# A change to a kernel

A Trainium2 kernel in raw Bass. Each change is traced through the code before it is run; then its result is given, and at the end why.

## The inputs

From the reference program:

~~~python
D_MODEL = 1024
BATCH = 1
SEQ = 1024
DEPTH = 2
CTX_LEN = 256
GRID_W = 64
N_MIXERS = 3
EPS = 1e-6
CONV_WIDTH = 31
HEAD_DIM = 64
N_Q_HEADS = D_MODEL // HEAD_DIM
N_KV_HEADS = N_Q_HEADS // 4
Q_PER_KV = N_Q_HEADS // N_KV_HEADS
WINDOW = 128
ATTN_BLOCK = 128
ROPE_BASE = 10000.0
GMLP_CHUNK = 128
GMLP_WIDTH = 2 * D_MODEL
GMLP_GROUP_DIM = 128
GMLP_GROUPS = GMLP_WIDTH // GMLP_GROUP_DIM
FFN_DIM = 2816
FFN_CONV_WIDTH = 3
kernel_name = "hybrid_interleaved_conv_swa_gmlp_dit"
_drawn_inputs = setup_inputs
def setup_inputs(seed: int = 0) -> dict:
    key = jax.random.key(seed)
    keys = jax.random.split(key, 32)
    ks = [keys[i] for i in range(32)]
    counter = [0]
    def nrm(shape, s):
        k = ks[counter[0]]
        counter[0] += 1
        return jax.random.normal(k, shape, jnp.float32) * s
    D = D_MODEL
    n_a = len(range(0, DEPTH, N_MIXERS))
    n_b = len(range(1, DEPTH, N_MIXERS))
    n_c = len(range(2, DEPTH, N_MIXERS))
    qkv_dim = (N_Q_HEADS + 2 * N_KV_HEADS) * HEAD_DIM
    return {
        "x": nrm((BATCH, SEQ, D), 1.0),
        "c": nrm((BATCH, D), 1.0),
        "ctx": nrm((BATCH, CTX_LEN, D), 1.0),
        "c_ctx": nrm((D,), 1.0),
        "ada_w": nrm((DEPTH, D, 6 * D), 0.5 * D ** -0.5),
        "ada_b": nrm((DEPTH, 6 * D), 0.02),
        "norm_g": 1.0 + nrm((DEPTH, 4, D), 0.02),
        "ffn_w_up": nrm((DEPTH, D, 2 * FFN_DIM), D ** -0.5),
        "ffn_conv_w": nrm((DEPTH, FFN_CONV_WIDTH, 2 * FFN_DIM), FFN_CONV_WIDTH ** -0.5),
        "ffn_conv_b": nrm((DEPTH, 2 * FFN_DIM), 0.02),
        "ffn_w_down": nrm((DEPTH, FFN_DIM, D), FFN_DIM ** -0.5),
        "cm_w_in": nrm((n_a, D, 2 * D), D ** -0.5),
        "cm_b_in": nrm((n_a, 2 * D), 0.02),
        "cm_dw_w": nrm((n_a, CONV_WIDTH, D), CONV_WIDTH ** -0.5),
        "cm_dw_b": nrm((n_a, D), 0.02),
        "cm_ln_g": 1.0 + nrm((n_a, D), 0.02),
        "cm_ln_b": nrm((n_a, D), 0.02),
        "cm_w_out": nrm((n_a, D, D), D ** -0.5),
        "cm_b_out": nrm((n_a, D), 0.02),
        "attn_w_qkv": nrm((n_b, D, qkv_dim), D ** -0.5),
        "attn_sink": nrm((n_b, N_Q_HEADS), 0.5),
        "attn_w_o": nrm((n_b, N_Q_HEADS * HEAD_DIM, D), D ** -0.5),
        "gm_w_in": nrm((n_c, D, 2 * GMLP_WIDTH), D ** -0.5),
        "gm_b_in": nrm((n_c, 2 * GMLP_WIDTH), 0.02),
        "gm_ln_g": 1.0 + nrm((n_c, GMLP_WIDTH), 0.02),
        "gm_ln_b": nrm((n_c, GMLP_WIDTH), 0.02),
        "gm_w_s": nrm((n_c, GMLP_GROUPS, GMLP_CHUNK, GMLP_CHUNK), GMLP_CHUNK ** -0.5),
        "gm_b_s": 1.0 + nrm((n_c, GMLP_GROUPS, GMLP_CHUNK), 0.02),
        "gm_w_out": nrm((n_c, GMLP_WIDTH, D), GMLP_WIDTH ** -0.5),
    }
def setup_inputs(seed=0):
    import zlib
    import numpy as np
    out = dict(_drawn_inputs(seed))
    spreads = {}
    factors = {'norm_g': 3.151,
     'ffn_conv_b': 5.347,
     'cm_b_in': 7.487,
     'cm_dw_b': 4.276,
     'cm_ln_g': 7.075,
     'cm_ln_b': 7.895,
     'cm_b_out': 4.562,
     'attn_sink': 64.0}
    for name, (base, spread) in spreads.items():
        noise = np.random.default_rng([zlib.crc32(name.encode()), seed]).standard_normal(out[name].shape)
        drawn = base * np.exp(spread * noise) if base else spread * noise
        out[name] = __import__('jax').numpy.asarray(drawn.astype(out[name].dtype))
    for name, factor in factors.items():
        out[name] = (out[name] * factor).astype(out[name].dtype)
    return out
~~~

## The kernel

This version passes the check below. Parts that the changes do not touch are left out, as marked.

~~~python
from contextlib import ExitStack
import numpy as np
import concourse.bass as bass
from concourse import mybir
ALU = mybir.AluOpType
ACT = mybir.ActivationFunctionType
F32 = mybir.dt.float32
F32R = mybir.dt.float32r
BF16 = mybir.dt.bfloat16
AX_X = mybir.AxisListType.X
ds = bass.ds
P = 128
D = 1024
KT = D // P
LAT, CTX = 1024, 256
TOK = LAT + CTX
FFN = 2816
FT = FFN // P
CW = 31
PAD = CW // 2
N_EVEN, N_ODD = CW // 2 + 2, CW // 2
HD = 64
NQ, NKV = 16, 4
QPK = NQ // NKV
BLK = 128
NB = LAT // BLK
NEG = -1e30
EPS = 1e-6
GROUPS = [[(0, 5), (5, 5), (10, 5), (15, 7)], [(0, 8), (8, 7), (15, 7)]]
N_MOD = 48
ADA_FIRST = 8
ADA_A, ADA_B = (2, 2, 2, 3, 3, 3, 3, 3), (3, 3, 3, 3, 3, 2, 1, 1)
GA, MIX, HALF, MIX1 = 660, 644, 640, 516
GB, MIXB = TOK - GA, TOK - MIX
ZA = PAD + MIX + PAD
ZB0 = MIX - PAD
ZC = LAT - ZB0 + PAD
ZB = ZC + CTX + PAD
CB = ZC + CTX - PAD
LAG = 5
AHEAD = 7
N_GROUPS = NB * NKV
N_HEADS = N_GROUPS * QPK
CONV_A = (20, 16, 21, 16, 14, 21, 21, 17)
CONV_B = (22, 22, 22, 22, 23, 9, 10, 14)
VEC = {}
def _vec_layout():
    at = 0
    for name, n in (("ada_b0", 48), ("ada_b1", 48), ("norm_g", 64), ("cmb_in", 16), ("dw_w", 8 * CW), ("dw_b", 8),
                    ("ln_g", 8), ("ln_b", 8), ("b_out", 8), ("cond", 16), ("sink", 16),
                    ("cw0", 4 * 2 * FT), ("cw1", 4 * 2 * FT), ("pick", 2)):
        VEC[name] = (at, n)
        at += n
    return at
NV = _vec_layout()
def ffn_pairs(layer):
    return [n for _, nf in GROUPS[layer] for n in (nf, 4)]
def stream_units():
    at, out = 0, {}
    for name, n in (("glu", 16), ("cm_out", 8), ("ffn0", 2 * sum(ffn_pairs(0))), ("qkv", 12), ("w_o", 8),
                    ("ffn1", 2 * sum(ffn_pairs(1)))):
        out[name] = at
        at += n
    return out, at
UNIT_AT, N_UNITS = stream_units()
def plan():
    glu_a, glu_b = dict(t0=0, n=GA), dict(t0=GA, n=GB)
    mix_a, mix_b = dict(t0=0, n=MIX), dict(t0=MIX, n=MIXB)
    A, B = dict(t0=0, n=HALF), dict(t0=HALF, n=HALF)
# ... lines 70 to 100 left out
    last = dict(kind="last", layer=1, which=1, chunk=B1, y="y4", sq=88, sums=77, updates=40, scaled=24)
# ... lines 102 to 124 left out
                    u = dict(kind=kind, tile=at_unit % 2 if at_unit < 4 else at_unit - 4, roped=chunk["t0"] < LAT and kind != "v",
                             r=at["r"], k=at["k"], v=at["v"], free=released[n % 2], t0=chunk["t0"], w=chunk["n"],
                             fresh=x["pres"][part]["n"] if n == 0 else None)
# ... lines 128 to 140 left out
    tiles = []
# ... lines 142 to 151 left out
def backbone(nc, xT, wstream, adastream, vec, consts, bconsts, rope, out):
    ph, n_pairs, pair_tiles = plan()
    assert len(pair_tiles) == n_pairs
    with ExitStack() as ctx:
        at = [(nc.sbuf_base + 31) // 32 * 32]
        def take(nbytes):
            a = at[0]
            at[0] += (nbytes + 31) // 32 * 32
            assert at[0] <= nc.sbuf_usable_end, at[0]
            return a
        def sb(name, shape, dt, offset):
            return nc.alloc_sbuf_tensor_at(name, shape, dt, offset=offset)
# ... lines 164 to 176 left out
        zA = sb("zA", [P, KT, ZA], F32, rZA)
# ... lines 178 to 185 left out
        T = sb("T", [P, KT, GA], F32, rT)
# ... lines 187 to 208 left out
        wide = {"zA": zA, "zB": zB, "T": T, "y4": sb("y4", [P, KT, 516], F32, rB),
                "t4": sb("t4", [P, KT, 516], F32, rB + KT * 516 * 4),
                "yA": sb("yA", [P, KT, MIX1], F32, rB), "yB": sb("yB", [P, KT, LAT - MIX1], F32, rB + KT * MIX1 * 4),
                "qB": qh[1], "o32": o32}
# ... lines 213 to 219 left out
        def wide_ap(name, w):
            if name == "T" and w == GB:
                return t_gb[:]
            return wide[name][:, :, 0:w]
# ... lines 224 to 227 left out
        mod = [sb(f"mod{l}", [P, 2, 48], F32, take(384)) for l in range(2)]
# ... lines 229 to 234 left out
        PS = ctx.enter_context(nc.psum_tensor("PS", [P, 8, 512], F32))
        def sem(name):
            return ctx.enter_context(nc.semaphore(name))
# ... lines 238 to 247 left out
        norm_step = sem("norm_step")
        squared, summed, y_scaled, h_updated = sem("squared"), sem("summed"), sem("y_scaled"), sem("h_updated")
        in_normed, in_modulated, in_hi, in_lo = sem("in_normed"), sem("in_modulated"), sem("in_hi"), sem("in_lo")
# ... lines 251 to 265 left out
        def above_zero(value):
            return not isinstance(value, int) or value > 0
        def repeat(eng, n, body):
            body(0)
            if n > 1:
                with eng.Fori(1, n) as i:
                    body(i)
        def repeat_or_unroll(eng, n, body, unroll):
            if unroll:
                for i in range(n):
                    body(i)
            else:
                repeat(eng, n, body)
        def first_of(i):
            return isinstance(i, int) and i == 0
        def tiles_of_pair(q):
            return pair_tiles[q] if isinstance(q, int) else KT
        def col(name, n):
            return vec_sb[:, ds(VEC[name][0] + n, 1)]
        def two(ap2, w):
            return ap2.rearrange("p (a b) -> p a b", a=2)
        def n_parts(w):
            return 1 if w <= 512 else 2
        def parted(ap2, w):
            return ap2.rearrange("p (a b) -> p a b", a=n_parts(w))
        def slot(j, w):
            a = n_parts(w)
            return PS[:, 2 * j:2 * j + a, 0:w // a]
        def ada_sums(tile, n):
            l = tile // N_MOD
            return PS[:, 5 - l, 416 + 2 * (tile - N_MOD * l):416 + 2 * (tile - N_MOD * l + n)]
        def misc(w, bank=4):
            return PS[:, bank:bank + 2, 0:w // 2]
        def segments(t0, w):
            out = []
            if t0 < LAT:
                out.append((0, min(w, LAT - t0), 0))
            if t0 + w > LAT:
                out.append((max(0, LAT - t0), min(w, t0 + w - LAT), 1))
            return out
        def wide_rms(ap, w):
            return ap.unsqueeze(1).to_broadcast([P, KT, w])
        def two_rms(w):
            return rms[:, 0:w].unsqueeze(1).to_broadcast([P, 2, w])
        def conv_out(k):
            return zA[:, k, 0:MIX] if k < KT else zB[:, k - KT, 0:MIXB]
        def ring(x, k):
            if x["y"] == "zA":
                return t_mix[:, k]
            if x["y"] == "yA":
                return sq_wo[:, k % 4]
            if x["y"] == "y4":
                return wide["t4"][:, k, 0:512]
            return acc[:, k % 2, 0:x.get("w", x["chunk"]["n"])]
        def ring_free(x, k):
            slots = dict(zA=8, zB=2, yA=4, yB=2, y4=8)[x["y"]]
            return max(1, k - slots) if k >= slots else 0
        def h_total(x):
            return t_wo[:, 7] if x["y"] == "yA" else cg[:, 0:HALF]
        def pre1_tiles(x, m):
            return (qh[1] if x["chunk"]["t0"] < LAT else o_low)[:, 2 * m:2 * m + 2]
        def pre1_ring(x, k):
            return qh[1][:, k] if x["chunk"]["t0"] < LAT else qh[1][:, 4 + k // 2, k % 2 * CTX:(k % 2 + 1) * CTX]
        def pre1_total(x):
            return ug[:, 0:x["chunk"]["n"]]
        def join_tiles(x, m):
            if x["y"] == "zA":
                return t_mix[:, 2 * m:2 * m + 2]
            if x["y"] == "yA":
                return t_wo[:, 2 * m:2 * m + 2]
            return (cgv if m % 2 == 0 else acc)[:, :, 0:HALF]
        def attn_keys(n):
            window = [b for b in (n - 1, n, n + 1) if 0 <= b < NB]
            masks = {2 + i: (mask_left if b < n else mask_right) for i, b in enumerate(window) if b != n}
            return [LAT // BLK, LAT // BLK + 1] + window, masks
        def cuts_by(n):
            return max(4, min(3 * n + 7, n + 13, N_HEADS))
        def o_tiles_of(g):
            return o_out[g // 16][:, 2 * (g % 4):2 * (g % 4) + 2, g % 16 // 4 * BLK:(g % 16 // 4 + 1) * BLK]
# ... lines 345 to 358 left out
                    def load(i, q0=q0, at=UNIT_AT[name] + 2 * first):
                        q = q0 + i
                        for j in range(2):
                            if above_zero(2 * q + j - 1):
                                sp.wait_ge(lo_ready, 2 * q + j - 1)
                            sp.dma_start(raw[:, j], wstream[at + 2 * i + j]).then_inc(loaded[j], 16)
# ... lines 365 to 372 left out
        def _(pool):
            nc.gpsimd.memset(silu_c[:], 0.0)
            nc.gpsimd.memset(eps_t[:], EPS).then_inc(eps_set, 1)
            pool.wait_ge(ada_used, ADA_FIRST)
            nc.gpsimd.memset(zA[:, :, 0:PAD], 0.0)
            nc.gpsimd.memset(zB[:, :, ZC - PAD:ZC], 0.0)
            nc.gpsimd.memset(zB[:, :, ZB - PAD:ZB], 0.0).then_inc(pad_set, 1)
# ... lines 380 to 396 left out
        def _(act):
            A = nc.scalar.activation
            def split(q, j):
                if isinstance(q, int) and q >= n_pairs:
                    return
                act.wait_ge(loaded[j], 16 * q + 16)
                if above_zero(2 * q + j - 1):
                    act.wait_ge(unit_done, 2 * q + j - 1)
                nt = tiles_of_pair(q)
                A(w_hi[:, j, 0:nt], raw[:, j, 0:nt], ACT.Copy).then_inc(hi_ready, 1)
            def ada_row_out(g):
                act.wait_ge(ada_used, g + 1)
                if above_zero(g - 1):
                    act.wait_ge(ada_turned, g - 1)
                A(ada_row[:, g % 2], PS[:, 6 + g % 2, 0:2 * P], ACT.Copy).then_inc(row_ready, 1)
            def squares(x, src, t):
                if above_zero(x["s"]):
                    act.wait_ge(norm_step, x["s"])
                if above_zero(x["n"]):
                    act.wait_ge(in_lo, 4 * x["n"])
                A(t, src, ACT.Square).then_inc(norm_step, 1)
            def root(s, w, bank=4):
                act.wait_ge(norm_step, s)
                A(two(rms[:, 0:w], w), misc(w, bank), ACT.Sqrt, bias=eps_t[:]).then_inc(norm_step, 1)
            def chunk_of(x):
                return x["chunk"]["t0"], x.get("w", x["chunk"]["n"])
            def pre_squares(x):
                t0, w = chunk_of(x)
                t, hs = wide_ap(x["t"], w), h[:, :, t0:t0 + w]
                if x["layer"] == 0 and x["which"] == 0:
                    act.wait_ge(h_loaded[t0 > 0], 16)
                squares(x, hs, t)
            def modulate(n, m, tiles, layer, which, t0):
                w = tiles.shape[2]
                act.wait_ge(in_normed, 4 * n + m + 1)
                if m == 0:
                    act.wait_ge(mod_ready, 6 if layer else 2 + 2 * which)
                for k in range(2):
                    for o, width, cnd in segments(t0, w):
                        md = mod[layer][:, cnd, 24 * which:24 * which + 24]
                        f = 2 * m + k
                        last = A(tiles[:, k, o:o + width], tiles[:, k, o:o + width], ACT.Identity,
                                 scale=md[:, 8 + f:9 + f], bias=md[:, f:f + 1])
                last.then_inc(in_modulated, 1)
            def high_part(n, m, tiles):
                act.wait_ge(in_modulated, 4 * n + m + 1)
                A(a_hi[:, 2 * m:2 * m + 2, 0:tiles.shape[2]], tiles, ACT.Copy).then_inc(in_hi, 1)
            def pre_tiles(x, m, last_reader):
                t0, w = chunk_of(x)
                tiles = wide_ap(x["t"], w)[:, 2 * m:2 * m + 2]
                modulate(x["n"], m, tiles, x["layer"], x["which"], t0)
                if m == 0 and above_zero(2 * last_reader):
                    act.wait_ge(unit_done, 2 * last_reader)
                high_part(x["n"], m, tiles)
            def post_squares(x):
                w = x["chunk"]["n"]
                if "after_ffn" in x:
                    act.wait_ge(y_added, x["d"])
                else:
                    act.wait_ge(evacuated, 2 * x["q"])
                squares(x, wide_ap(x["y"], w), wide_ap(x["t"], w))
            def store(x):
                t0, w = chunk_of(x)
                act.wait_ge(norm_step, x["s"] + 9)
                act.dma_start(out[:, :, t0:t0 + w], h[:, :, t0:t0 + w]).then_inc(stored, 16)
            def pre1_square(x, k, updates):
                t0, w = x["chunk"]["t0"], x["chunk"]["n"]
                act.wait_ge(h_updated, updates + k + 1)
                A(pre1_ring(x, k), h[:, k, t0:t0 + w], ACT.Square).then_inc(squared, 1)
            def h_square(x, k):
                act.wait_ge(h_updated, x["updates"] + k + 1)
                act.wait_ge(summed, x["sums"] + 7 + ring_free(x, k))
                A(ring(x, k)[:, 0:x["w"]], h[:, k, x["t0"]:x["t0"] + x["w"]], ACT.Square).then_inc(squared, 1)
            def ln_silu(x, m):
                act.wait_ge(in_normed, 4 * x["n"] + m + 1)
                for k in (2 * m, 2 * m + 1):
                    last = A(zB[:, k, 0:MIXB], zB[:, k, 0:MIXB], ACT.Silu, scale=col("ln_g", k), bias=col("ln_b", k))
                last.then_inc(in_modulated, 1)
            def y_square(x, k):
                if above_zero(ring_free(x, k)):
                    act.wait_ge(summed, x["sums"] + ring_free(x, k))
                w = x["chunk"]["n"]
                A(ring(x, k)[:, 0:w], wide[x["y"]][:, k, 0:w], ACT.Square).then_inc(squared, 1)
            def cm_units(x):
                q0, w = x["q"], x["chunk"]["n"]
                for v in range(KT):
                    q, j = q0 + v // 2, v % 2
                    if v:
                        split(q + j, 1 - j)
                    act.wait_ge(unit_done, 2 * q + j + 1)
                    y = wide[x["y"]][:, v, 0:w]
                    A(parted(y, w), slot(j, w), ACT.Identity, bias=col("b_out", v)).then_inc(evacuated, 1)
                    act.wait_ge(evacuated, 2 * q + j + 1)
                    y_square(x, v)
# ... lines 491 to 494 left out
            for x in ph:
# ... lines 496 to 524 left out
                if kind == "glu":
                    w, host = ch["n"], x["host"]
                    n = host["n"]
                    for i in range(8):
# ... lines 529 to 533 left out
                        if host["kind"] == "pre" and i == 3:
                            root(host["s"] + 5, GB)
                        if host["kind"] == "ln" and i == 6:
                            act.wait_ge(norm_step, host["s"] + 6)
                            A(t_mix[:], zA[:, :, 0:MIX], ACT.Square).then_inc(norm_step, 1)
                        if host["kind"] == "ln" and i == 7:
                            root(host["s"] + 11, MIX)
                        if g:
                            act.wait_ge(glu_done, g)
                        act.wait_ge(unit_done, 2 * q + 1)
                        A(parted(ug[:, 0:w], w), slot(0, w), ACT.Identity, bias=col("cmb_in", i)).then_inc(evacuated, 1)
                        split(q + 1, 0)
                        ada_row_out(ga)
                        if host["kind"] == "ln" and i == 7:
                            for m in range(4):
                                act.wait_ge(in_normed, 4 * n + m + 1)
                                for k in (2 * m, 2 * m + 1):
                                    last = A(t_mix[:, k], zA[:, k, 0:MIX], ACT.Silu, scale=col("ln_g", k), bias=col("ln_b", k))
                                last.then_inc(in_modulated, 1)
                        act.wait_ge(unit_done, 2 * q + 2)
                        tiles = t_gb if host["kind"] == "pre" else t_mix
                        if i == 7:
                            for m in range(2):
                                high_part(n, m, tiles[:, 2 * m:2 * m + 2])
                        A(parted(uv[:, 0:w], w), slot(1, w), ACT.Sigmoid, bias=col("cmb_in", 8 + i)).then_inc(evacuated, 1)
                        if i == 7:
                            for m in range(2, 4):
                                high_part(n, m, tiles[:, 2 * m:2 * m + 2])
                        split(q + 1, 1)
                        if rows > 1:
                            ada_row_out(ga + 1)
                        if host["kind"] == "pre" and i == 0:
                            pre_squares(host)
                        if host["kind"] == "pre" and i in (5, 6):
                            for m in range(2 * (i - 5), 2 * (i - 4)):
                                modulate(n, m, t_gb[:, 2 * m:2 * m + 2], 0, 0, GA)
                if kind == "cm":
                    cm_units(x)
                if kind == "join":
                    root(s + 1, MIX, 2)
                    for k in range(KT):
                        h_square(x, k)
                    root(s + 4, MIX, 2)
                    for m in range(4):
                        tiles = join_tiles(x, m)
                        modulate(x["n"], m, tiles, 0, 1, x["t0"])
                        high_part(x["n"], m, tiles)
                        if m == 1:
                            split(q0, 1)
                if kind == "wo":
                    act.wait_ge(o_stored, N_GROUPS)
                    for m in range(4):
                        two_m = slice(2 * m, 2 * m + 2)
                        A(a_hi[:, two_m, 0:512], o32[:, two_m], ACT.Copy)
                        A(a_hi[:, two_m, 512:MIX1], qh[0][:, two_m, 0:MIX1 - 512], ACT.Copy).then_inc(o_hi_ready, 1)
                        if m == 0:
                            split(q0, 1)
                    for v in range(2 * KT):
                        q, j, u = q0 + v // 2, v % 2, v % KT
                        if v:
                            split(q + j, 1 - j)
                        w, y = (MIX1, "yA") if v < KT else (LAT - MIX1, "yB")
                        if v == KT:
                            root(s + 1, MIX1)
                        if v == KT + 6:
                            root(s + 4, MIX1)
                        if v == KT + 7:
                            act.wait_ge(unit_done, 2 * q0 + KT)
                            for m in range(2):
                                modulate(x["n"], m, join_tiles(x, m), 1, 1, 0)
                                high_part(x["n"], m, join_tiles(x, m))
                        act.wait_ge(unit_done, 2 * q + j + 1)
                        A(parted(wide[y][:, u, 0:w], w), slot(j, w), ACT.Copy).then_inc(evacuated, 1)
                        if v < KT:
                            act.wait_ge(evacuated, 2 * q + j + 1)
                            y_square(x, v)
                        if v < 4:
                            A(ob_hi[:, 2 * v:2 * v + 2], qh[0][:, 2 * v:2 * v + 2, MIX1 - 512:512], ACT.Copy).then_inc(o_hi_ready, 1)
                        if KT < v < KT + 5:
                            h_square(x, 2 * u - 2)
                            h_square(x, 2 * u - 1)
                    split(q0 + 8, 1)
                    for m in range(2, 4):
                        modulate(x["n"], m, join_tiles(x, m), 1, 1, 0)
                        high_part(x["n"], m, join_tiles(x, m))
                if kind == "ffn":
                    w, n_out, l = x["w"], ch["n"], x["layer"]
                    groups = GROUPS[l]
                    end = len(groups) - 1
                    z_hi = z_parts[l][0]
                    q, p, d = x["q"], x["p"], x["d"]
# ... lines 625 to 627 left out
                    for gi, (f0, nf) in enumerate(groups):
                        def zh(p, i):
                            act.wait_ge(prod_done, p + 1)
                            A(z_hi[:, ds(i, 1), 0:n_out], cv[:, 0:n_out].unsqueeze(1), ACT.Copy).then_inc(zh_done, 1)
                        def first_tap(dst, j, f):
                            return A(parted(dst[:, 0:w], w), slot(j, w), ACT.Identity, scale=col(f"cw{l}", f * 4 + 1),
                                     bias=col(f"cw{l}", f * 4 + 3))
                        def up(i, q=q, p=p, d=d, f0=f0, gi=gi):
# ... lines 636 to 673 left out
                            if tail and gi == end and i in (5, 6):
                                for m in range(2 * (i - 5), 2 * (i - 4)):
                                    modulate(tail["n"], m, wide_ap(tail["t"], tail["w"])[:, 2 * m:2 * m + 2], tail["layer"],
                                             tail["which"], tail["chunk"]["t0"])
                            if ln and gi == end:
# ... lines 679 to 749 left out
                        if join and gi == end:
                            act.wait_ge(unit_done, 2 * x["inner"]["q"] + 8)
                            for m in range(4):
                                tiles = join_tiles(join, m)
                                modulate(join["n"], m, tiles, 0, 1, HALF)
                                high_part(join["n"], m, tiles)
                                if m == 1:
                                    split(q, 1)
                if kind == "qkv":
                    post, (pre_a1, pre_b1, pre_c1) = x["post"], x["pres"]
                    def key_or_value_out(u, at_unit):
                        j, t0, w, g = at_unit % 2, u["t0"], u["w"], 2 * u["tile"]
                        if u["kind"] == "k":
                            if u["roped"]:
# ... lines 764 to 770 left out
                        if u["kind"] == "v":
                            act.wait_ge(v_turned, u["v"] + 1)
                            A(v_sb[:, t0 // BLK:(t0 + w) // BLK, u["tile"] * P:(u["tile"] + 1) * P],
                              PS[:, 6 + j, 0:w].rearrange("p (a b) -> p a b", b=P), ACT.Copy).then_inc(v_stored, 1)
                    for t in range(30):
# ... lines 776 to 788 left out
                        if t in (9, 10):
                            for m in range(2 * (t - 9), 2 * (t - 8)):
                                modulate(pre_b1["n"], m, pre1_tiles(pre_b1, m), 1, 0, 512)
                        if t in (14, 15):
                            act.wait_ge(in_lo, 4 * pre_b1["n"] + 4)
# ... lines 794 to 797 left out
                        if t in (21, 22):
                            for m in range(2 * (t - 21), 2 * (t - 20)):
                                modulate(pre_c1["n"], m, pre1_tiles(pre_c1, m), 1, 0, LAT)
                        if t >= 2:
                            key_or_value_out(x["list"][t - 2], t - 2)
# ... lines 803 to 864 left out
        def _(dve):
            TT, TS, STT = nc.vector.tensor_tensor, nc.vector.tensor_scalar, nc.vector.scalar_tensor_tensor
            conv_at = [0]
            def split(q, j):
                if isinstance(q, int) and q >= n_pairs:
                    return
                dve.wait_ge(hi_ready, 2 * q + j + 1)
                nt = tiles_of_pair(q)
                TT(w_lo[:, j, 0:nt], raw[:, j, 0:nt], w_hi[:, j, 0:nt].bitcast(F32), ALU.subtract).then_inc(lo_ready, 1)
            def conv_tap(k, t):
                m, z = (MIX, zA[:, k]) if k < KT else (CB, zB[:, k - KT])
                even, odd, out_k = acc[:, 0, 0:m], acc[:, 1, 0:m], conv_out(k)
                if t < CW:
                    src, tap = z[:, t:t + m], col("dw_w", k % KT * CW + t)
                if t == 0:
                    dve.wait_ge(glu_done, k + 1)
                    if k:
                        dve.wait_ge(dw_even, N_EVEN * k)
                    TS(even, src, tap, col("dw_b", k % KT), ALU.mult, ALU.add).then_inc(dw_even, 1)
                elif t == 1:
                    TS(odd, src, tap, 0.0, ALU.mult, ALU.add).then_inc(dw_odd, 1)
                elif t == CW:
                    dve.wait_ge(dw_even, N_EVEN * k + N_EVEN - 1)
                    dve.wait_ge(dw_odd, N_ODD * k + N_ODD)
                    if k >= KT:
                        TT(out_k[:, 0:LAT - MIX], even[:, 0:LAT - MIX], odd[:, 0:LAT - MIX], ALU.add)
                        out_k, even, odd = out_k[:, LAT - MIX:MIXB], even[:, CB - CTX:CB], odd[:, CB - CTX:CB]
                    TT(out_k, even, odd, ALU.add).then_inc(dw_even, 1)
                elif t % 2 == 0:
                    dve.wait_ge(dw_even, N_EVEN * k + t // 2)
                    STT(even, src, tap, even, ALU.mult, ALU.add).then_inc(dw_even, 1)
                else:
                    dve.wait_ge(dw_odd, N_ODD * k + t // 2)
                    STT(odd, src, tap, odd, ALU.mult, ALU.add).then_inc(dw_odd, 1)
            def conv(n):
                for op in range(conv_at[0], min(conv_at[0] + n, 2 * KT * (CW + 1))):
                    conv_tap(op // (CW + 1), op % (CW + 1))
                    conv_at[0] = op + 1
            def sum_tiles(s, t):
                for i, n in enumerate((4, 2, 1)):
                    dve.wait_ge(norm_step, s + i)
                    TT(t[:, 0:n], t[:, 0:n], t[:, n:2 * n], ALU.add).then_inc(norm_step, 1)
            def invert(s, w):
                dve.wait_ge(norm_step, s)
                nc.vector.reciprocal(rms[:, 0:w], rms[:, 0:w]).then_inc(norm_step, 1)
            def modulation(l, f0, f1, used, ready):
                at_b, at_g = VEC[f"ada_b{l}"][0], VEC["norm_g"][0] + 32 * l
                dve.wait_ge(ada_turned, used)
                for cnd in range(2):
                    sums = ada_sums(N_MOD * l + f0, f1 - f0).rearrange("p (f a) -> p a f", a=2)[:, cnd, :]
                    last = TT(mod[l][:, cnd, f0:f1], sums, vec_sb[:, at_b + f0:at_b + f1], ALU.add)
                last.then_inc(mod_ready, 1)
                dve.wait_ge(mod_ready, ready + 1)
                for cnd in range(2):
                    for which in range(2):
                        m = mod[l][:, cnd, 24 * which:24 * which + 24]
                        g = at_g + 16 * which
                        if f0 <= 24 * which + 8 < f1:
                            last = STT(m[:, 8:16], m[:, 8:16], 1.0, vec_sb[:, g:g + 8], ALU.add, ALU.mult)
                        if f0 <= 24 * which + 16 < f1:
                            last = TT(m[:, 16:24], m[:, 16:24], vec_sb[:, g + 8:g + 16], ALU.mult)
                last.then_inc(mod_ready, 1)
                dve.wait_ge(mod_ready, ready + 2)
            def pre_normed(x, m):
                t0, w = x["chunk"]["t0"], x["w"]
                dve.wait_ge(norm_step, x["s"] + 7)
                TT(wide_ap(x["t"], w)[:, 2 * m:2 * m + 2], h[:, 2 * m:2 * m + 2, t0:t0 + w], two_rms(w), ALU.mult).then_inc(in_normed, 1)
            def modulate_next(x, m):
                dve.wait_ge(in_modulated, 4 * x["n"] + m)
                for k in (2 * m, 2 * m + 1):
                    for o, width, cnd in segments(x["chunk"]["t0"], x["w"]):
                        tile = wide_ap(x["t"], x["w"])[:, k, o:o + width]
                        last = TS(tile, tile, mod[0][:, cnd, 8 + k:9 + k], mod[0][:, cnd, k:k + 1], ALU.mult, ALU.add)
                last.then_inc(in_modulated, 1)
            def remainder(n, m, tiles):
                w = tiles.shape[2]
                dve.wait_ge(in_hi, 4 * n + m + 1)
                TT(a_lo[:, 2 * m:2 * m + 2, 0:w], tiles, a_hi[:, 2 * m:2 * m + 2, 0:w].bitcast(F32), ALU.subtract).then_inc(in_lo, 1)
            def pre_remainder(x, m):
                remainder(x["n"], m, wide_ap(x["t"], x["w"])[:, 2 * m:2 * m + 2])
            def post_scale(x):
                w = x["chunk"]["n"]
                y = wide_ap(x["y"], w)
                dve.wait_ge(norm_step, x["s"] + 7)
                TT(y, y, wide_rms(rms[:, 0:w], w), ALU.mult).then_inc(norm_step, 1)
            def post_update(x, first, last_k):
                t0, w = x["chunk"]["t0"], x["chunk"]["n"]
                y = wide_ap(x["y"], w)
                dve.wait_ge(norm_step, x["s"] + 8)
                for k in range(first, last_k):
                    for o, n, cnd in segments(t0, w):
                        hk = h[:, k, t0 + o:t0 + o + n]
                        at_gate = 24 * x["which"] + 16 + k
                        last = STT(hk, y[:, k, o:o + n], mod[x["layer"]][:, cnd, at_gate:at_gate + 1], hk, ALU.mult, ALU.add)
                if last_k == KT:
                    last.then_inc(norm_step, 1)
            def sum_square(sums, sq, k, total, tile):
                dve.wait_ge(squared, sq + k + 1)
                if k == 1:
                    TT(total, tile(0), tile(1), ALU.add).then_inc(summed, 1)
                if k > 1:
                    dve.wait_ge(summed, sums + k - 1)
                    TT(total, total, tile(k), ALU.add).then_inc(summed, 1)
            def cm_sum(x, k):
                w = x["chunk"]["n"]
                sum_square(x["sums"], x["sq"], k, rms[:, 0:w], lambda i: ring(x, i)[:, 0:w])
            def h_sum(x, k):
                sum_square(x["sums"] + 7, x["sq"] + 8, k, h_total(x), lambda i: ring(x, i)[:, 0:x["w"]])
            def join_scale(x, k):
                w = x["chunk"]["n"]
                y = wide[x["y"]][:, k, 0:w]
                dve.wait_ge(norm_step, x["s"] + 3)
                TT(y, y, rms[:, 0:w], ALU.mult).then_inc(y_scaled, 1)
            def join_update(x, k):
                t0, w = x["chunk"]["t0"], x["chunk"]["n"]
                y = wide[x["y"]][:, k, 0:w]
                dve.wait_ge(y_scaled, x.get("scaled", x["updates"]) + k + 1)
                for o, n, cnd in segments(t0, w):
                    hk = h[:, k, t0 + o:t0 + o + n]
                    at_gate = 24 * x.get("which", 0) + 16 + k
                    last = STT(hk, y[:, o:o + n], mod[x["layer"]][:, cnd, at_gate:at_gate + 1], hk, ALU.mult, ALU.add)
                last.then_inc(h_updated, 1)
            def join_tail(x, q, begun=0):
                for m in range(begun, 5):
                    if m < 4:
                        dve.wait_ge(norm_step, x["s"] + 6)
                        if x["y"] == "zB" and m > 1:
                            dve.wait_ge(in_lo, 4 * x["n"] + m - 1)
                        TT(join_tiles(x, m), h[:, 2 * m:2 * m + 2, x["t0"]:x["t0"] + x["w"]], two_rms(x["w"]),
                           ALU.mult).then_inc(in_normed, 1)
                    if m:
                        remainder(x["n"], m - 1, join_tiles(x, m - 1))
                    if m == 2:
                        split(q, 1)
            def post0_scale(x, first, last_k):
                y = wide[x["y"]]
                dve.wait_ge(norm_step, x["s"] + 3)
                TT(y[:, first:last_k, 0:LAT - HALF], y[:, first:last_k, 0:LAT - HALF],
                   rms[:, 0:LAT - HALF].unsqueeze(1).to_broadcast([P, last_k - first, LAT - HALF]), ALU.mult).then_inc(norm_step, 1)
            def post0_scale_context(x):
                TT(o_low[:], wide[x["y"]][:, :, LAT - HALF:HALF], wide_rms(rms[:, LAT - HALF:HALF], CTX), ALU.mult).then_inc(norm_step, 1)
            def post0_update(x, first, last_k):
                for k in range(first, last_k):
                    dve.wait_ge(norm_step, x["s"] + 4 + k // 4)
                    hk = h[:, k, HALF:LAT]
                    STT(hk, wide[x["y"]][:, k, 0:LAT - HALF], mod[0][:, 0, 40 + k:41 + k], hk, ALU.mult, ALU.add).then_inc(h_updated, 1)
            def post0_update_context(x, first, last_k):
                dve.wait_ge(norm_step, x["s"] + 6)
                for k in range(first, last_k):
                    hk = h[:, k, LAT:TOK]
                    STT(hk, o_low[:, k], mod[0][:, 1, 40 + k:41 + k], hk, ALU.mult, ALU.add).then_inc(h_updated, 1)
            def pre1_sum(x, first, last_k):
                for k in range(first, last_k):
                    sum_square(x["sums"], x["sq"], k, pre1_total(x), lambda i: pre1_ring(x, i))
            def pre1_normed(x, m):
                t0, w = x["chunk"]["t0"], x["chunk"]["n"]
                dve.wait_ge(norm_step, x["s"] + 3)
                TT(pre1_tiles(x, m), h[:, 2 * m:2 * m + 2, t0:t0 + w], two_rms(w), ALU.mult).then_inc(in_normed, 1)
            def narrow_scale(x):
                w = x["chunk"]["n"]
                dve.wait_ge(norm_step, x["s"] + 3)
                y = wide[x["y"]]
                TT(y[:], y[:], wide_rms(rms[:, 0:w], w), ALU.mult).then_inc(norm_step, 1)
            def narrow_update(x, first, last_k):
                t0, w = x["chunk"]["t0"], x["chunk"]["n"]
                dve.wait_ge(norm_step, x["s"] + 4)
                for k in range(first, last_k):
                    hk = h[:, k, t0:t0 + w]
                    last = STT(hk, wide[x["y"]][:, k], mod[1][:, 0, 16 + k:17 + k], hk, ALU.mult, ALU.add)
                if last_k == KT:
                    last.then_inc(norm_step, 1)
            def ln_first_sum(s):
                for i, n in enumerate((4, 2, 1)):
                    if i:
                        dve.wait_ge(norm_step, s + i)
                        TT(t_mix[:, 0:n], t_mix[:, 0:n], t_mix[:, n:2 * n], ALU.add).then_inc(norm_step, 1)
                    else:
                        dve.wait_ge(dw_even, N_EVEN * KT)
                        dve.wait_ge(norm_step, s)
                        TT(t_mix[:, 0:4], zA[:, 0:4, 0:MIX], zA[:, 4:8, 0:MIX], ALU.add).then_inc(norm_step, 1)
            def ln_mean_out(s, w):
                dve.wait_ge(norm_step, s)
                nc.vector.tensor_copy(two(rms[:, 0:w], w), misc(w)).then_inc(norm_step, 1)
            def ln_centre(s, z, w, first=0, last_m=4):
                dve.wait_ge(norm_step, s)
                for m in range(first, last_m):
                    last = TT(z[:, 2 * m:2 * m + 2, 0:w], z[:, 2 * m:2 * m + 2, 0:w], two_rms(w), ALU.subtract)
                if last_m == 4:
                    last.then_inc(norm_step, 1)
            def mean_sum(k):
                total = rms[:, 0:MIXB]
                if k == 1:
                    dve.wait_ge(dw_even, N_EVEN * 2 * KT)
                    TT(total, zB[:, 0, 0:MIXB], zB[:, 1, 0:MIXB], ALU.add).then_inc(summed, 1)
                else:
                    dve.wait_ge(summed, 7 + k - 1)
                    TT(total, total, zB[:, k, 0:MIXB], ALU.add).then_inc(summed, 1)
            def square_sum(k):
                sum_square(14, 16, k, rms[:, 0:MIXB], lambda r: acc[:, r % 2, 0:MIXB])
# ... lines 1064 to 1097 left out
            def ln_normed(s, z, w, m):
                dve.wait_ge(norm_step, s)
                TT(z[:, 2 * m:2 * m + 2, 0:w], z[:, 2 * m:2 * m + 2, 0:w], two_rms(w), ALU.mult).then_inc(in_normed, 1)
            dve.wait_ge(const_loaded, 48)
            for x in ph:
# ... lines 1103 to 1129 left out
                if kind == "glu":
# ... lines 1131 to 1133 left out
                    if pre:
                        parts = [(zA, PAD, 0, GA - 1), (zB, 0, ZB0, GA)]
                        dve.wait_ge(pad_set, 1)
                    else:
                        parts = [(zB, GA - ZB0, 0, LAT - GA), (zB, ZC, LAT - GA, GB)]
                    for i in range(8):
# ... lines 1140 to 1153 left out
                        if not pre and i == 5:
                            ln_mean_out(hs + 4, MIX)
                            ln_centre(hs + 5, zA, MIX)
                        if not pre and i == 1:
                            modulation(0, 16, 48, N_MOD // 2, 2)
# ... lines 1159 to 1172 left out
                        if not pre and i == 4:
                            assert conv_at[0] >= KT * (CW + 1)
                            ln_first_sum(hs)
                        if not pre and i == 5:
                            sum_tiles(hs + 7, t_mix)
                            split(q + 2, 0)
                        if not pre and i == 6:
                            invert(hs + 12, MIX)
                            for m in range(4):
                                ln_normed(hs + 13, zA, MIX, m)
                            split(q + 2, 0)
                            conv(taps - ahead)
# ... lines 1185 to 1237 left out
                if kind == "ffn":
# ... lines 1239 to 1248 left out
                    for gi, (f0, nf) in enumerate(groups):
                        def zl(p, i):
                            dve.wait_ge(zh_done, p + 1)
                            TT(z_lo[:, ds(i, 1), 0:n_out], cv[:, 0:n_out].unsqueeze(1), z_hi[:, ds(i, 1), 0:n_out].bitcast(F32),
                               ALU.subtract).then_inc(zl_done, 1)
                        def conv3(u, dst, signal, mid, p, f):
                            if not ln:
                                TS(dst[:, 0:n_out], u[:, 0:n_out], col(f"cw{l}", f * 4 + 1), col(f"cw{l}", f * 4 + 3),
                                   ALU.mult, ALU.add).then_inc(mid, 1)
                                dve.wait_ge(mid, p - FT + 1)
                            left, right = col(f"cw{l}", f * 4), col(f"cw{l}", f * 4 + 2)
                            edge = u_edge[:, ds(f, 1)]
                            cuts = [(1, n_out)] if cut_at is None else [(1, cut_at), (cut_at + 1, n_out)]
                            if not leftmost:
                                STT(dst[:, 0:1], edge, left, dst[:, 0:1], ALU.mult, ALU.add)
                            for lo, hi in cuts:
                                last = STT(dst[:, lo:hi], u[:, lo - 1:hi - 1], left, dst[:, lo:hi], ALU.mult, ALU.add)
# ... lines 1266 to 1343 left out
                        def down(i, q=q, d=d, gi=gi, p=p, nf=nf):
                            q = q + i
                            for j in range(2):
# ... lines 1347 to 1365 left out
                                if gi:
# ... lines 1367 to 1369 left out
                                    yk = wide[x["y"]][:, ds(v, 1), 0:n_out]
                                    TT(yk, (ug, uv)[j][:, 0:n_out].unsqueeze(1), yk, ALU.add).then_inc(y_added, 1)
                                if narrow and gi == 0 and v < 4:
                                    narrow_update(head, 4 + v, 5 + v)
# ... lines 1374 to 1386 left out
                if kind == "qkv":
# ... lines 1388 to 1401 left out
                    def rope_last(at_unit):
                        u, j = x["list"][at_unit], at_unit % 2
                        if not u["roped"]:
                            return
                        t0, w, r3 = u["t0"], u["w"], 3 * u["r"]
                        dve.wait_ge(rot_done, u["r"] + 1)
                        dve.wait_ge(rope_step, r3 + 1)
                        TT(rb[j][:, 0:w], PS[:, 4 + j, 0:w], rope_sb[:, 1, t0:t0 + w], ALU.mult).then_inc(rope_step, 1)
                        dve.wait_ge(rope_step, r3 + 2)
                        dst = tb[j][:, 0:w] if u["kind"] == "k" else qh[t0 // 512][:, u["tile"], 0:w]
                        TT(dst, tb[j][:, 0:w], rb[j][:, 0:w], ALU.add).then_inc(rope_step, 1)
                    def key_low(at_unit):
                        u, j = x["list"][at_unit], at_unit % 2
                        if u["kind"] != "k":
                            return
                        t0, w, g = u["t0"], u["w"], 2 * u["tile"]
                        dve.wait_ge(k_hi, u["k"] + 1)
                        src = tb[j] if u["roped"] else rb[j]
                        TT(ks[64:128, g, t0:t0 + w], src[0:64, 0:w], ks[0:64, g, t0:t0 + w].bitcast(F32), ALU.subtract)
                        TT(ks[64:128, g + 1, t0:t0 + w], src[64:128, 0:w], ks[64:128, g + 1, t0:t0 + w].bitcast(F32),
                           ALU.subtract).then_inc(k_lo, 1)
# ... lines 1423 to 1471 left out
                if kind == "attn":
                    def cut(at_cut):
                        g, part = at_cut // 4, at_cut % 4
                        dve.wait_ge(qs_cut, at_cut + 1)
                        cb, kv = g % 16 // 4 * BLK, g % 4
                        sh = part // 2 * 64
                        dh = sh if part % 2 == 0 else 64 - sh
                        heads = slice(4 * kv + part // 2, 4 * kv + 4, 2)
                        STT(qs_lo[dh:dh + 64, heads, :], qh[g // 16][sh:sh + 64, 2 * kv:2 * kv + 2, cb:cb + BLK], HD ** -0.5,
                            qs_hi[sh:sh + 64, heads, :].bitcast(F32), ALU.mult, ALU.subtract).then_inc(qs_ready, 1)
                    for c in range(cuts_by(-1)):
                        cut(c)
                    for n in range(N_HEADS + LAG + 2):
# ... lines 1485 to 1489 left out
                        if n < N_HEADS:
# ... lines 1491 to 1504 left out
                            if hh == QPK - 1:
                                at_sink = VEC["sink"][0] + 4 * (g % 4)
                                dve.wait_ge(neg_max, n + 1)
                                if above_zero(g - 1):
                                    dve.wait_ge(den_ready, g - 1)
                                TT(soft[:, 3, g % 2, :], vec_sb[:, at_sink:at_sink + QPK], soft[:, 1, g % 2, :], ALU.add).then_inc(sink_shifted, 1)
                        if n % QPK == 0 and 0 < n <= N_HEADS:
                            done, b = g - 1, (g - 1) % 2
                            dve.wait_ge(sink_done, done + 1)
                            TT(soft[:, 2, b, :], soft[:, 2, b, :], soft[:, 3, b, :], ALU.add).then_inc(den_ready, 1)
                            dve.wait_ge(den_ready, done + 1)
                            if above_zero(4 * (done - 1)):
# ... lines 1517 to 1522 left out
        def _(pe):
            MM = nc.tensor.matmul
# ... lines 1525 to 1540 left out
            def ones_product(ap, w, bank, start, stop):
                n = w // 2
                for m in range(2):
                    last = MM(PS[:, bank + m, 0:n], ones, ap[:, m * n:(m + 1) * n], start=start, stop=stop)
                return last
            def average(s, t0_ap, w, bank=4):
                pe.wait_ge(norm_step, s)
                ones_product(t0_ap, w, bank, True, True).then_inc(norm_step, 1)
            def average_summed(sums, total, w, bank=4):
                pe.wait_ge(summed, sums)
                ones_product(total, w, bank, True, True).then_inc(norm_step, 1)
            def ada_rows(g, weights):
                if g >= ADA_FIRST:
                    pe.wait_ge(ada_loaded[g % 2], 16 * ((g - ADA_FIRST) // 2 + 1))
                if above_zero(g - 1):
                    pe.wait_ge(row_ready, g - 1)
                for k in range(KT):
                    c0 = 32 * (k % 4)
                    last = MM(PS[c0:c0 + 32, 6 + g % 2, 0:2 * P], silu_c[:, k, :], weights[:, k, :], start=(k < 4), stop=(k >= 4),
                              tile_position=(0, c0))
                last.then_inc(ada_used, 1)
            def ada_turn(g):
                pe.wait_ge(row_ready, g + 1)
                for r in range(2):
                    last = MM(ada_sums(2 * g + r, 1), ada_row[:, g % 2, r * P:(r + 1) * P], vec_sb[:, ds(VEC["pick"][0], 2)],
                              start=True, stop=True)
                last.then_inc(ada_turned, 1)
            def ada_next(g):
                if g > ADA_FIRST:
                    ada_turn(g - 1)
                ada_rows(g, ada_slot[1 - g % 2])
# ... lines 1572 to 1631 left out
                    def y_average(x=x):
                        average_summed(x["sums"] + 7, rms[:, 0:MIX1], MIX1)
                    def h_average(x=x):
                        average_summed(x["sums"] + 14, h_total(x), MIX1)
                    def o_tiles(m):
                        pe.wait_ge(o_lo_ready, m + 1)
# ... lines 1638 to 1674 left out
                        def z_whole(p=p):
                            pe.wait_ge(zl_done, p)
                        def sums_of_squares():
                            average_summed(28, rms[:, 0:MIXB], MIXB)
                        def sums_of_h():
                            average_summed(35, cg[:, 0:HALF], HALF)
                        def down(i, q=q, p=p, nf=nf, n=ch["n"], gi=gi):
                            for j in range(2):
                                if first_of(i) and j == 0:
                                    pe.wait_ge(zl_done, p - 1)
                                mid = {}
                                if first_of(i) and j == 0:
                                    mid[nf - 1] = z_whole
                                if join and gi == end and 2 * i + j == 0:
                                    mid[4] = sums_of_squares
                                if join and gi == end and 2 * i + j == 6:
                                    mid[1] = sums_of_h
                                unit(q + i, j, z_hi, z_lo, n, nf, mid)
# ... lines 1693 to 1696 left out
                    def post_average():
                        average_summed(post["sums"] + 7, rms[:, 0:HALF], HALF, 6)
                    def b1_average():
                        average_summed(pre_b1["sums"] + 7, pre1_total(pre_b1), 512, 6)
                    def c1_average():
                        pe.wait_ge(v_stored, 4)
                        average_summed(pre_c1["sums"] + 7, pre1_total(pre_c1), CTX, 6)
# ... lines 1704 to 1748 left out
                    def turn(m):
                        nk = len(attn_keys(m // 16)[0])
                        pe.wait_ge(prob_scaled, m + 1)
                        if above_zero(m):
                            pe.wait_ge(pT_ready, m)
                        for t in range(nk):
                            last = nc.tensor.transpose(PS[:, 4 + t // 4, t % 4 * BLK:(t % 4 + 1) * BLK],
                                                       prob[m // QPK % 2][:, m % QPK, t * BLK:(t + 1) * BLK], ident)
                        last.then_inc(turned, 1)
# ... lines 1758 to 1801 left out
def tiles_of(w, cols):
    k = w.shape[0] // P
    v = w.reshape(k, P, w.shape[1] // P, P)
    return [v[:, :, f, :].transpose(1, 0, 2) for f in cols]
def kernel(**inputs):
# ... lines 1807 to 1810 left out
    def ffn_units(l):
        up, down = x["ffn_w_up"][l], x["ffn_w_down"][l]
        dv = down.reshape(FT, P, KT, P)
        units = []
        for f0, nf in GROUPS[l]:
            for f in range(f0, f0 + nf):
                units += tiles_of(up, [f, FT + f])
            rows = list(range(f0, f0 + nf)) + [f0] * (8 - nf)
            units += [dv[rows][:, :, n, :].transpose(1, 0, 2) for n in range(KT)]
        return units
# ... lines 1821 to 1829 left out
    def cols(v):
        return np.ascontiguousarray(v.reshape(-1, P).T)
    def conv_cols(l):
        taps = np.stack([*x["ffn_conv_w"][l], x["ffn_conv_b"][l]])
        return taps.reshape(4, 2 * FT, P).transpose(2, 1, 0).reshape(P, -1)
    cond = np.stack([x["c"][0], x["c_ctx"]]).reshape(2, KT, P).transpose(2, 1, 0).reshape(P, 16)
    dw = x["cm_dw_w"][0].reshape(CW, KT, P).transpose(2, 1, 0).reshape(P, KT * CW)
    vec = np.concatenate([cols(x["ada_b"][0]), cols(x["ada_b"][1]), cols(x["norm_g"]), cols(x["cm_b_in"][0]), dw,
                          cols(x["cm_dw_b"][0]), cols(x["cm_ln_g"][0]), cols(x["cm_ln_b"][0]), cols(x["cm_b_out"][0]), cond,
                          np.broadcast_to(x["attn_sink"][0][None, :], (P, NQ)), conv_cols(0), conv_cols(1),
                          np.tile(np.eye(32, 2, dtype=np.float32), (4, 1))], axis=1)
# ... lines 1841 to 1846 left out
    args = [nc.dram_tensor(k, v.shape, mybir.dt.from_np(v.dtype), kind="ExternalInput").ap() for k, v in arrays.items()]
    out = nc.dram_tensor("out", (P, KT, LAT), F32, kind="ExternalOutput").ap()
# ... lines 1849 to 1853 left out
~~~

## The check

Each version is built for the chip and then run in the instruction-level simulator with its race detector on. The run must end, and the outputs must be finite and agree with the reference within bounds. A version can fail by a data race, a semaphore race, a deadlock, NaN or inf, wrong values, a read of memory that it has not written, or a refusal by the build. The simulator fills memory that was never written with NaN and refuses most reads of bytes that still belong to an earlier tile.

## Change 1, to the kernel above

~~~diff
--- before.py
+++ after.py
@@ -576,7 +576,8 @@
                     root(s + 4, MIX, 2)
                     for m in range(4):
                         tiles = join_tiles(x, m)
-                        modulate(x["n"], m, tiles, 0, 1, x["t0"])
+                        if m % 2 == 0:
+                            modulate(x["n"], m, tiles, 0, 1, x["t0"])
                         high_part(x["n"], m, tiles)
                         if m == 1:
                             split(q0, 1)
@@ -984,6 +985,13 @@
                     at_gate = 24 * x.get("which", 0) + 16 + k
                     last = STT(hk, y[:, o:o + n], mod[x["layer"]][:, cnd, at_gate:at_gate + 1], hk, ALU.mult, ALU.add)
                 last.then_inc(h_updated, 1)
+            def join_modulate(x, m):
+                assert x["t0"] + x["w"] <= LAT
+                dve.wait_ge(in_modulated, 4 * x["n"] + m)
+                for k in range(2):
+                    tile, f = join_tiles(x, m)[:, k], 24 + 2 * m + k
+                    last = TS(tile, tile, mod[0][:, 0, 8 + f:9 + f], mod[0][:, 0, f:f + 1], ALU.mult, ALU.add)
+                last.then_inc(in_modulated, 1)
             def join_tail(x, q, begun=0):
                 for m in range(begun, 5):
                     if m < 4:
@@ -992,6 +1000,8 @@
                             dve.wait_ge(in_lo, 4 * x["n"] + m - 1)
                         TT(join_tiles(x, m), h[:, 2 * m:2 * m + 2, x["t0"]:x["t0"] + x["w"]], two_rms(x["w"]),
                            ALU.mult).then_inc(in_normed, 1)
+                    if x["y"] == "zA" and m in (1, 3):
+                        join_modulate(x, m)
                     if m:
                         remainder(x["n"], m - 1, join_tiles(x, m - 1))
                     if m == 2:
~~~

### Trace

1. The diff.
 - ACT, `kind == "join"`: `modulate` is now issued only for m = 0 and 2. `high_part` stays for all m. This touches `t_mix` tiles, `in_normed` and `in_modulated`.
 - DVE: new `join_modulate(x, m)` has an assert on the range, a wait on `in_modulated`, two `TS` in place on `join_tiles(x, m)` with `mod[0]`, and one increment of `in_modulated`.
 - DVE, `join_tail`: calls it when `x["y"] == "zA"` and m is 1 or 3, between the `in_normed` multiply and `remainder(m - 1)`.

2. Do the two gates cover the same phases? The ACT block uses `root(s + 1, MIX, 2)`, which is the width of the zA half. The joins with zB and yA call `modulate` for every m in the ffn and wo blocks, and the DVE gate excludes them. The assert sees the first half, with a width of at most 644 from the tiles; starting at token 0, that is below 1024. The entry's literal is in `plan`, partly left out. Nothing printed contradicts the match.

3. Are the columns right? ACT takes `md = mod[0][:, cnd, 24:48]`, scale `md[:, 8 + 2m + k]`, bias `md[:, 2m + k]`. DVE takes f = 24 + 2m + k. For m = 1, k = 0 that is scale column 34 and bias column 26, and ACT's are 24 + 10 = 34 and 24 + 2 = 26. For m = 3, k = 1 it is 39 and 31 on both. The first half holds only latents, so `cnd` 0 agrees. `TS` with two [P, 1] fp32 scalars and an SBUF output is a legal VectorE form, already used by `modulate_next`.

4. Count of `in_modulated`, base 4n. ACT m = 0 raises it to 4n+1. DVE m = 1 waits for 4n+1 and raises it to 4n+2. ACT `high_part` m = 1 waits for `4 * n + m + 1` = 4n+2 before ACT issues `modulate` m = 2, which raises to 4n+3. DVE m = 3 waits for 4n+3 and gives 4n+4, which `high_part` m = 3 awaits. The increments of the two engines are chained, so no wait can be met by a different one.

5. Can it stall? DVE at m = 1 needs ACT m = 0, which needs `in_normed` 4n+1, given at DVE m = 0, and `mod_ready` 4, a wait that ACT already had. DVE at m = 2 runs `remainder(1)` on `in_hi` 4n+2; ACT's `high_part` 1 follows from the m = 1 increment. DVE at m = 3 needs ACT m = 2, whose `in_normed` 4n+3 came at DVE m = 2. ACT's `split(q0, 1)` stands between but it already preceded DVE's own `split(q, 1)`. The cycle does not close.

6. Who orders the new reads after the multiply that fills the tile? On DVE, trip m = 1 issues:
 - `TT(join_tiles(x, m), h[...], two_rms(x["w"]), ALU.mult).then_inc(in_normed, 1)`, writing `t_mix[:, 2:4]` and raising to 4n+2;
 - `dve.wait_ge(in_modulated, 4 * x["n"] + m)`, value 4n+1;
 - `TS(tile, tile, ...)` reading `t_mix[:, 2]`, then `t_mix[:, 3]`.
 Could the wait imply that the multiply has finished? Value 4n+1 comes from ACT's m = 0 activation, whose own wait is `act.wait_ge(in_normed, 4 * n + m + 1)` = 4n+1. That is met by the multiply of m = 0. Nothing in the chain waits for 4n+2. Previously ACT waited for 4n+2 itself in `modulate(m = 1)`; that wait left with the removed call, and no replacement stands on DVE.

7. Does the queue order save it? The Trainium skill's VectorE page says that the pipeline drain does not make a same-engine read after write safe, and that a semaphore is needed; it measured stale tails. The kernel's other lines keep to this: `conv_tap` waits on `dw_even` between dependent taps, `join_update` waits on `y_scaled`. Here the second `TS` reads tile 3, the tail of what the multiply wrote, and the first `TS` directly follows the writer. Both also write in place over bytes that the multiply writes.

8. Trip m = 3 repeats it. The wait is for 4n+3, supplied by ACT m = 2, which waited for `in_normed` 4n+3. The multiply of m = 3 raises 4n+4, and nobody waits for that before the `TS` on `t_mix[:, 6]`.

9. Downstream, `high_part(1)` reads after the DVE increment, and `remainder(1)` waits on `in_hi`. The second `TS` carries the only increment; the first precedes it on one queue, in the style of the older loops. The failure is already earlier.

10. Weighing: the columns, counts and progress hold. What remains is a read and rewrite of `t_mix` on DVE with no semaphore path from its producer, present on every schedule at m = 1 and again at m = 3. The race detector should report it at the first `TS` of m = 1, ahead of any comparison of values. The forecast is a data race.

Verdict before the run: it fails with a data race (chance of passing: 6 in 100).

### Result

The version failed with a data race.

~~~text
RaceCondition: Single-core race (core 0)
READ(t_mix_66) without proper synchronization with prior op WRITE(t_mix_66) which is DVE instruction #496, but this READ is only synchronized with DVE instructions through #495.
Prior Instruction I-6234 : DVE TensorTensor wait:S[norm_step]>=33 out=[dt.float32@t_mix_66_set+1288:[[5152, 128], [1, 1288]]] in=[dt.float32@h_49_set+2560:[[10240, 128], [1280, 2], [1, 644]], dt.float32@rms_96_set:[[660, 128], [0, 2], [1, 644]]] op=AluOpType.mult  update:S[in_normed]++1
Current Instruction I-6236 : DVE TensorScalarPtr wait:S[in_modulated]>=13 out=[dt.float32@t_mix_66_set+1288:[[5152, 128], [1, 644]]] in=[dt.float32@t_mix_66_set+1288:[[5152, 128], [1, 644]], dt.float32@mod0_100_set+34:[[96, 128], [1, 1]], dt.float32@mod0_100_set+26:[[96, 128], [1, 1]]] op0=AluOpType.mult reverse0=False op1=AluOpType.add reverse1=False apply_transpose=False is_tensor_scalar_addr=False is_scalar_tensor_tensor=False is_tensor_tensor_scan=False negate_second_output=False 
~~~

## Trying a fix

Step 6 found it: I-6234 is the multiply for m = 1, raising in_normed, and I-6236 is the first TS, whose S[in_modulated]>=13 is 4n+1 with n = 3. Step 8 names m = 3. One wait inside join_modulate for in_normed 4n+m+1 covers both.

~~~diff
--- before.py
+++ after.py
@@ -988,4 +988,5 @@
             def join_modulate(x, m):
                 assert x["t0"] + x["w"] <= LAT
+                dve.wait_ge(in_normed, 4 * x["n"] + m + 1)
                 dve.wait_ge(in_modulated, 4 * x["n"] + m)
                 for k in range(2):
~~~

The wait needs 14 at m = 1 and 16 at m = 3, each reached by the multiply just issued on DVE, so it cannot stall and orders both TS after their producer. No count changes; in_modulated still alternates between ACT and DVE in a chain. The first TS has no increment of its own, but modulate_next has that form. A second fault hidden behind this one, in a left-out line, is the remaining risk and looks small. Chance of passing: 93 in 100.

The patched version passed the check.

The pass confirms that the one wait cures the fault in both trips, m = 1 and m = 3, and that no later fault was hidden behind it; the patched version was not run on a chip. It orders only each `TS` after the multiply that fills its tiles and gives up no part of the change. The same wait could stand in `join_tail`, just before the call of `join_modulate`.

## Why change 1 failed

The rule that decides: a read on DVE of what DVE has just written needs a wait or an explicit drain between the two; the pipeline drain, as step 7 takes from the Trainium skill's VectorE page, does not make it safe. Before the change ACT's own `in_normed` wait in `modulate` ordered these reads. Harm on a chip is unclear: the page says one intervening op removed the stale tail, and here the tail half is read one op later.

The trace in hindsight. Step 6 decided it, by following the awaited value back to the previous tile's multiply. The message bears out the pair, and also the columns 34 and 26 that step 3 computed. Step 7 cites the stale tail but leaves out the same page's remark that one intervening DVE op removed it, which bears on chip harm and not on the checker's verdict. Step 2 rested on `plan`, partly left out; the patched version, which keeps the same gates and assert, settles it for this check, together with the counts of step 4 and the progress of step 5.

To carry over. When an in-place step moves from another engine onto the engine that produces its input, check that the moved step still waits, directly or through a chain, for the count that the producer raises for this tile or for one that a later compute instruction of the producer's engine raises, or that an explicit drain stands between; a chain that reaches back only to the previous tile's count does not cover it.
